# A change to a kernel

A Trainium2 kernel in Tile. Each change is traced through the code before it is run; then its result is given, and at the end why.

## The inputs

From the reference program:

~~~python
D_MODEL = 1024
BATCH = 1
SEQ = 512
DEPTH = 2
HEAD_DIM = 64
RET_HEADS = 4
DSA_HEADS = 4
DIL_HEADS = 8
RET_W = RET_HEADS * HEAD_DIM
DSA_W = DSA_HEADS * HEAD_DIM
DIL_W = DIL_HEADS * HEAD_DIM
D_MIX = RET_W + DSA_W + DIL_W
RET_CHUNK = 128
RET_ROPE_BASE = 10000.0
KV_LATENT = 128
IDX_HEADS = 8
IDX_DIM = 64
TOPK_MAX = 256
QUERY_BLOCK = 128
DIL_PATTERNS = ((128, 1), (512, 4), (2048, 16))
D_FF = 4 * D_MODEL
NORM_EPS = 1e-6
RET_COLS = 4 * RET_W
DSA_SIZES = (DSA_W, KV_LATENT, IDX_HEADS * IDX_DIM, IDX_DIM, IDX_HEADS)
DSA_COLS = sum(DSA_SIZES)
DIL_COLS = 3 * DIL_W
N_IN = RET_COLS + DSA_COLS + DIL_COLS
CHUNK = 64
Q_BLOCK = 128
FOX_HEADS = 8
FOX_HEAD_DIM = 64
FOX_WIDTH = FOX_HEADS * FOX_HEAD_DIM
POOL_WINDOWS = (2, 4, 8, 16)
POOL_GROUPS = len(POOL_WINDOWS)
POOL_WIDTH = D_MODEL - FOX_WIDTH
POOL_GROUP_DIM = POOL_WIDTH // POOL_GROUPS
EVEN_IN_WIDTH = 3 * FOX_WIDTH + FOX_HEADS + POOL_WIDTH
LRU_WIDTH = D_MODEL
LRU_HEADS = 4
CONV_WIDTH = 4
def setup_inputs(seed=0):
    out = dict(first_inputs(seed))
    for name, value in second_inputs(seed + 1).items():
        if name != "x":
            out[name + "_2"] = value
    return out
def setup_inputs(seed=0):
    import zlib
    import numpy as np
    out = dict(_drawn_inputs(seed))
    spreads = {}
    factors = {'ret_norm_w': 5.451,
     'dsa_kv_norm_w': 8.0,
     'od_conv_b_2': 3.669,
     'od_b_a_2': 56.383,
     'od_b_x_2': 23.049}
    for name, (base, spread) in spreads.items():
        noise = np.random.default_rng([zlib.crc32(name.encode()), seed]).standard_normal(out[name].shape)
        drawn = base * np.exp(spread * noise) if base else spread * noise
        out[name] = jnp.asarray(drawn.astype(out[name].dtype))
    for name, factor in factors.items():
        out[name] = (out[name] * factor).astype(out[name].dtype)
    return out
~~~

## The kernel

This version passes the check below. Parts that the changes do not touch are left out, as marked.

~~~python
import numpy as np
from contextlib import contextmanager
import concourse.bass as bass
import concourse.tile as tile
from concourse import mybir
from concourse._compat import with_exitstack
F = mybir.dt.float32
R = mybir.dt.float32r
B = mybir.dt.bfloat16
AF = mybir.ActivationFunctionType
OP = mybir.AluOpType
AX = mybir.AxisListType
S = 512
NB = 4
EPS = 1e-6
BIG = 1e30
TAKEN = -2e30
QOFF = [0, 128, 384, 768]
SOFF = [0, 512, 1024, 896]
TGROUPS = [[0], [1, 3], [2]]
_C = {}
_n = 0
# ... lines 23 to 25 left out
NCONST = _n
_V = {}
# ... lines 28 to 33 left out
NVEC = _n
def host_constants():
# ... lines 36 to 38 left out
    def put(name, v):
        o, w = _C[name]
        out[:, o:o + w] = v
    put("ident", np.eye(128))
    d = p + 384 - c
    mult = ((d >= 0) & (d <= 128)).astype(np.float64) + ((d >= 0) & (d % 4 == 0)) + ((d >= 0) & (d % 16 == 0))
    put("nlc", np.where(mult > 0, -np.log(np.maximum(mult, 1.0)), BIG))
    put("causal", np.where(d >= 0, 0.0, BIG))
    half = 32
    inv = np.float32(10000.0) ** (-np.arange(half, dtype=np.float32) / np.float32(half))
    ang = (np.arange(S, dtype=np.float32)[:, None] * inv.astype(np.float32)[None, :]).astype(np.float32)
    cos, sin = np.cos(ang).T, np.sin(ang).T
# ... lines 51 to 61 left out
    rc = np.zeros((128, 4, 16))
    for g, w in enumerate((2, 4, 8, 16)):
        rc[:, g, :] = 1.0 / np.minimum(np.arange(1, 17), w)
    put("rcount", rc.reshape(128, 64))
    return out, np.stack(tables).astype(np.float32), np.stack(decay).astype(np.float32)
def host_arrays(inp):
    g = {k: np.asarray(v) for k, v in inp.items()}
    out = {}
    def fm(w):
        k, n = w.shape
        return np.ascontiguousarray(
            w.reshape(k // 128, 128, n // 128, 128).transpose(2, 1, 0, 3).reshape(n // 128, 128, k))
    def tm(w):
        n = w.shape[1]
        return np.ascontiguousarray(w.reshape(2, 4, 128, n).transpose(0, 2, 1, 3).reshape(2, 128, 4 * n))
    def halves(w):
        return np.ascontiguousarray(
            w.reshape(2, 4, 128, 4, 2, 128).transpose(0, 3, 2, 4, 1, 5).reshape(2, 4, 128, 1024))
    out["x"] = np.ascontiguousarray(g["x"][0].T)
    out["const"], out["tables"], out["decay"] = host_constants()
    def feat(v):
        return v.reshape(-1, 128).T
    vec = np.zeros((128, NVEC), np.float32)
    def put(name, v):
        o, w = _V[name]
        vec[:, o:o + w] = v
    put("attn_norm", feat(g["attn_norm_w"]))
    put("mlp_norm", feat(g["mlp_norm_w"]))
    put("final_norm", feat(g["final_norm_w"]))
    put("ret_norm", feat(g["ret_norm_w"]))
    put("kv_norm", feat(g["dsa_kv_norm_w"]))
    for n in ("mix_pre", "mix_post", "ffn_pre", "ffn_post"):
        put(n, feat(g[n + "_g_2"]))
    put("pool_scale", feat(g["ev_pool_scale_2"]))
    put("conv_w", feat(g["od_conv_w_2"]))
    put("conv_b", feat(g["od_conv_b_2"]))
    put("b_a", feat(g["od_b_a_2"]))
    put("b_x", feat(g["od_b_x_2"]))
    put("lam", feat(g["od_lam_2"]))
    put("b_f", np.broadcast_to(np.tile(g["ev_b_f_2"].reshape(-1), 4)[None], (128, 32)))
    out["vec"] = vec
    w = g["w_in"]
    o = [0, 256, 512, 768, 1024, 1280, 1408, 1920, 1984, 1992, 2504, 3016, 3528]
    (rq, rk, rv, rg, dq, ckv, qi, ki, wi, lq, lk, lv) = [w[:, :, a:b] for a, b in zip(o[:-1], o[1:])]
    fmcols = np.concatenate([ki, ki, qi, ckv, dq, rq, rk, rg, lq, lk], axis=2)
    out["w1fm"] = np.stack([fm(fmcols[l]) for l in range(2)])
    rvw = np.concatenate([rv, wi], axis=2)
    out["w1ret"] = np.stack([tm(rvw[l]) for l in range(2)])
    out["w1dil"] = np.stack([np.stack([tm(lv[l][:, :256]), tm(lv[l][:, 256:])]) for l in range(2)])
    out["w1kv"] = np.concatenate([g["dsa_w_uk"], g["dsa_w_uv"]], axis=2)
    wo = g["w_out"]
    out["w1out"] = np.stack([fm(np.concatenate([wo[l, :256], wo[l, 512:]])) for l in range(2)])
    out["w1dsa"] = np.stack([fm(wo[l, 256:512]).reshape(2, 4, 128, 256).transpose(0, 2, 1, 3).reshape(2, 128, 1024)
                             for l in range(2)])
    out["w1up"] = np.stack([fm(g["w_up"][l]) for l in range(2)])
    out["w1down"] = np.stack([np.stack([fm(g["w_down"][l][1024 * i:1024 * i + 1024]) for i in range(4)])
                              for l in range(2)])
    e = g["ev_w_in_2"][0]
    q, k, v, f, u = e[:, :512], e[:, 512:1024], e[:, 1024:1536], e[:, 1536:1544], e[:, 1544:]
    out["evfm"] = fm(np.concatenate([q, k, u], axis=1))
    out["evv0"] = tm(np.concatenate([v[:, :256], f], axis=1))
    out["evv1"] = tm(v[:, 256:])
    out["evpool"] = np.ascontiguousarray(g["ev_pool_w_2"][0].transpose(1, 0, 2).reshape(128, 512))
    out["evout"] = halves(g["ev_w_out_2"][0])
    out["gate"] = np.stack([fm(g["ffn_w_gate_2"][l]) for l in range(2)])
    out["up"] = np.stack([fm(g["ffn_w_up_2"][l]) for l in range(2)])
    dn = g["ffn_w_down_2"]
    out["down012"] = np.stack([np.stack([fm(dn[l][768 * i:768 * i + 768]) for i in range(3)]) for l in range(2)])
    out["down3"] = np.stack([fm(dn[l][2304:]) for l in range(2)])
    out["odin"] = fm(g["od_w_in_2"][0])
    wa = g["od_w_a_2"][0].reshape(4, 2, 128, 2, 128).transpose(0, 2, 3, 1, 4).reshape(4, 128, 512)
    wx = g["od_w_x_2"][0].reshape(4, 2, 128, 2, 128).transpose(0, 2, 3, 1, 4).reshape(4, 128, 512)
    out["odgate"] = np.ascontiguousarray(np.concatenate([wa, wx], axis=2))
    out["odout"] = fm(g["od_w_out_2"][0])
    return out
class Net:
    def __init__(self, ctx, tc, I, out):
        self.tc, self.nc, self.I, self.out = tc, tc.nc, I, out
        nc = self.nc
        P = lambda name, bufs: ctx.enter_context(tc.tile_pool(name=name, bufs=bufs))
        PS = lambda name, bufs: ctx.enter_context(tc.tile_pool(name=name, bufs=bufs, space=bass.MemoryType.PSUM))
        self.cp = P("const", 1)
        self.wp = P("weights", 3)
        self.xp = P("normed", 8)
        self.tp = P("temps", 4)
        self.sp = P("small", 4)
        self.mm_ps = PS("mm", 4)
        self.st_ps = PS("st", 3)
        self.av_ps = PS("av", 1)
        self.uid = 0
        self.bg = None
        self.later = []
        self.const = self.cp.tile([128, NCONST], F, name="const_sb")
        self.vec = self.cp.tile([128, NVEC], F, name="vec_sb")
        self.x = [self.cp.tile([128, S], F, name=f"x{c}") for c in range(8)]
        nc.scalar.dma_start(self.vec, I["vec"])
        self.identb = self.cp.tile([128, 128], B, name="identb")
        nc.vector.memset(self.identb, 0.0)
        zero = self.cp.tile([128, 128], R, name="zero")
        nc.vector.memset(zero.bitcast(F), 0.0)
        self.keep_warm(14, of=zero)
        self.early = [self.wp.tile([128, 1056], F, tag="raw", name=self.name("raw")) for _ in range(3)]
        for c in range(8):
            nc.sync.dma_start(self.x[c], I["x"][c * 128:(c + 1) * 128, :])
            if c in (0, 3):
                cols = slice(c // 3 * 512, c // 3 * 512 + 512)
                for i, raw in enumerate(self.early):
                    nc.sync.dma_start(raw[:, cols], I["w1fm"][0, i, :, cols])
        nc.sync.dma_start(self.const, I["const"])
        self.ones2 = self.cp.tile([128, 2], F, name="ones2")
        nc.vector.memset(self.ones2, 1.0)
        self.mhalf = self.cp.tile([128, 8], F, name="mhalf")
        nc.vector.memset(self.mhalf, -0.5)
        self.ident = self.c("ident")
        nc.vector.tensor_copy(self.identb, self.ident)
    def c(self, name, a=0, b=None):
        o, w = _C[name]
        return self.const[:, o + a:o + (w if b is None else b)]
    def v(self, name, a, b=None):
        o, _ = _V[name]
        return self.vec[:, o + a:o + (a + 1 if b is None else b)]
    def name(self, s):
        self.uid += 1
        return f"{s}_{self.uid}"
    @contextmanager
    def phase(self, **bufs):
        with self.tc.tile_pool(name=self.name("phase"), bufs=1, reuse_waits="tile") as pool:
            self.pool, self.bufs = pool, bufs
            yield
    def get(self, tag, width, dt=F):
        return self.pool.tile([128, width], dt, tag=tag, name=self.name(tag), bufs=self.bufs[tag])
    def act(self):
        t = self.get("act", 2 * S, R)
        return t[:, :S], t[:, S:]
    def normed(self):
        t = self.xp.tile([128, 2 * S], R, tag="xg", name=self.name("xg"))
        return t[:, :S], t[:, S:]
    def temp(self, tag="t", bufs=None, width=S):
        kw = {} if bufs is None else {"bufs": bufs}
        return self.tp.tile([128, width], F, tag=tag, name=self.name(tag), **kw)
    def small(self, w=4, tag="s", bufs=None):
        kw = {} if bufs is None else {"bufs": bufs}
        if w > 4:
            return self.pool.tile([128, w], F, tag=f"{tag}{w}", name=self.name(tag), bufs=bufs or 2)
        return self.sp.tile([128, w], F, tag=f"{tag}{w}", name=self.name(tag), **kw)
    def mm_tile(self):
        return self.mm_ps.tile([128, S], F, tag="mm", name=self.name("mm"))
    def st_tile(self):
        return self.st_ps.tile([128, S], F, tag="st", name=self.name("st"))
    def av_tile(self):
        return self.av_ps.tile([128, S], F, tag="av", name=self.name("av"))
    def load(self, src, width):
        raw = self.wp.tile([128, 1056], F, tag="raw", name=self.name("raw"))
        self.nc.sync.dma_start(raw[:, :width], src)
        return raw
    def weights(self, src, width, low=None):
        nc = self.nc
        step = width // 2 if self.early else width
        raw = self.early.pop(0) if self.early else self.load(src, width)
        hi = self.wp.tile([128, 1056], R, tag="whi", name=self.name("whi"))
        lo = self.wp.tile([128, 1056], R, tag="wlo", name=self.name("wlo"))
        for a in range(0, width, step):
            sl = slice(a, a + step)
            nc.scalar.activation(hi[:, sl], raw[:, sl], AF.Copy)
            (low or nc.gpsimd).tensor_sub(lo[:, sl], raw[:, sl], hi[:, sl].bitcast(F))
        return hi, lo
    def split(self, t, low=None, to=None):
        nc = self.nc
        hi, lo = to or self.act()
        nc.scalar.activation(hi, t, AF.Copy)
        (low or nc.vector).tensor_sub(lo, t, hi.bitcast(F))
        return hi, lo
    def stacked(self, t, low=None):
        nc = self.nc
        ab = self.act()
        for h, s in enumerate(ab):
            own, other = slice(64 * h, 64 * h + 64), slice(64 - 64 * h, 128 - 64 * h)
            nc.scalar.activation(s[own], t[own], AF.Copy)
            (low or nc.vector).tensor_sub(s[other], t[own], s[own].bitcast(F))
        return ab
    def doubled(self, t, low=None):
        nc = self.nc
        ab, lo = self.act(), [self.get("lo", S, R) for _ in range(2)]
        for h, s in enumerate(ab):
            own, other = slice(64 * h, 64 * h + 64), slice(64 - 64 * h, 128 - 64 * h)
            nc.gpsimd.memset(lo[h][other].bitcast(F), 0.0)
            nc.scalar.activation(s[own], t[own], AF.Copy)
            nc.scalar.activation(s[other], t[own], AF.Copy)
            (low or nc.vector).tensor_sub(lo[h][own], t[own], s[own].bitcast(F))
        return ab, lo
    def head_product(self, ps, hh, stacked, rows, doubled, cols, last=True):
        mm = self.nc.tensor.matmul
        a, (b, lo) = stacked[hh], doubled
        mm(ps, a[:, rows], b[hh][:, cols], start=True, stop=False, skip_group_check=True)
        self.last_mm = mm(ps, a[:, rows], lo[hh][:, cols], start=False, stop=last, skip_group_check=True)
    def split_scaled(self, x, g, to=None):
        nc = self.nc
        hi, lo = to or self.act()
        nc.scalar.activation(hi, x, AF.Copy, scale=g)
        self.last_low = nc.vector.scalar_tensor_tensor(lo, x, g, hi.bitcast(F), op0=OP.mult, op1=OP.subtract)
        return hi, lo
    def mm3(self, ps, w, a, first, last):
        mm = self.nc.tensor.matmul
        mm(ps, w[0], a[0], start=first, stop=False, skip_group_check=True)
        mm(ps, w[0], a[1], start=False, stop=False, skip_group_check=True)
        self.last_mm = mm(ps, w[1], a[0], start=False, stop=last, skip_group_check=True)
    def fm_tile(self, w, acts, off=0):
        return self.fm_tiles([(w, off)], acts)[0]
    def fm_tiles(self, ws, acts):
        ps = [self.mm_tile() for _ in ws]
        n = len(acts)
        together = max(n - 2, 0)
        order = [(k, i) for k in range(together) for i in range(len(ws))]
        order += [(k, i) for i in range(len(ws)) for k in range(together, n)]
        for k, i in order:
            w, off = ws[i]
            sl = slice(off + k * 128, off + (k + 1) * 128)
            self.mm3(ps[i], (w[0][:, sl], w[1][:, sl]), acts[k], k == 0, k == n - 1)
            if i == len(ws) - 1 and k in (1, 4, 7):
                self.tick()
        self.catch_up()
        return ps
    def catch_up(self):
        for f in self.later:
            f()
        self.later = []
    def token_sums(self, x, g):
        nc, out = self.nc, []
        for k in range(4):
            b = [self.temp() for _ in range(2)]
            for i in range(2):
                nc.scalar.activation(b[i], x[k + 4 * i], AF.Copy, scale=g(k + 4 * i))
            (b11, b12), (b21, b22) = [(t[:, :256], t[:, 256:]) for t in b]
            f = self.get("sum", 2 * S)
            t1, t2, t3, t4 = [f[:, 256 * i:256 * i + 256] for i in range(4)]
            nc.gpsimd.tensor_sub(t1, b12, b11)
            nc.gpsimd.tensor_sub(t2, b22, t1)
            nc.gpsimd.tensor_sub(t3, b22, b12)
            nc.gpsimd.tensor_sub(t4, b21, t2)
            t = self.get("tok", 4 * S, R)
            hi, lo = t[:, :2 * S], t[:, 2 * S:]
            nc.scalar.activation(hi, f, AF.Copy)
            nc.vector.tensor_sub(lo, f, hi.bitcast(F))
            out.append((hi, lo))
        return out
    def pair_weights(self, src):
        nc = self.nc
        r0, r1 = (self.load(a, 1024) for a in src)
        (a11, a12), (a21, a22) = [(r[:, :S], r[:, S:2 * S]) for r in (r0, r1)]
        def parts(t, width, tags):
            pool = self.wp if tags[0] == "whi" else self.pool
            kw = {} if tags[0] == "whi" else {"bufs": self.bufs[tags[0]]}
            w = 1056 if tags[0] == "whi" else 1024
            hi, lo = (pool.tile([128, w], R, tag=tag, name=self.name(tag), **kw) for tag in tags)
            nc.scalar.activation(hi[:, :width], t, AF.Copy)
            nc.vector.tensor_sub(lo[:, :width], t, hi[:, :width].bitcast(F))
            return hi, lo
        a1 = parts(r0[:, :1024], 1024, ("whi", "wlo"))
        p, q = self.get("sum", 2 * S), self.get("sum", 2 * S)
        s1, s2, s3, s4 = p[:, :S], p[:, S:], q[:, :S], q[:, S:]
        nc.gpsimd.tensor_add(s1, a21, a22)
        nc.gpsimd.tensor_sub(s2, s1, a11)
        s12 = parts(p, 1024, ("shi", "slo"))
        nc.gpsimd.tensor_sub(s3, a11, a21)
        nc.gpsimd.tensor_sub(s4, a12, s2)
        s34 = parts(q, 1024, ("shi", "slo"))
        a2 = parts(a22, 512, ("whi", "wlo"))
        return a1, s12, s34, a2
    def seven(self, src, xg, tok, post):
        nc = self.nc
        a1, s12, s34, a2 = self.pair_weights(src)
        half = (slice(0, 256), slice(256, 512))
        def plain(j, i):
            return lambda k: tuple(part[:, half[i]] for part in xg[4 * j + k])
        def summed(i):
            return lambda k: tuple(part[:, 256 * i:256 * i + 256] for part in tok[k])
        def product(ps, w, j, b, first):
            for k in range(4):
                sl = slice(512 * j + 128 * k, 512 * j + 128 * k + 128)
                self.mm3(ps, (w[0][:, sl], w[1][:, sl]), b(k), first and k == 0, k == 3)
        p1, p2, p3 = (t[:, :256] for t in (self.mm_tile(), self.mm_tile(), self.st_tile()))
        r = self.get("r", 768)
        r1, r2, r3 = (r[:, 256 * i:256 * i + 256] for i in range(3))
        product(p1, a1, 0, plain(0, 0), True)
        product(p2, s12, 1, summed(1), True)
        product(p3, s12, 0, summed(0), True)
        nc.scalar.activation(r1, p1, AF.Copy)
        nc.vector.tensor_add(r2, p2, r1)
        yield
        t, u = self.temp(), self.temp()
        product(p1, a1, 1, plain(1, 0), False)
        product(p2, s34, 0, summed(2), False)
        nc.scalar.activation(t[:, half[0]], p1, AF.Copy)
        nc.vector.tensor_add(r3, p2, r1)
        nc.vector.tensor_add(u[:, half[1]], p3, r3)
        yield
        product(p2, a2, 0, summed(3), False)
        product(p3, s34, 1, plain(1, 1), False)
        nc.vector.tensor_add(u[:, half[0]], p2, r1)
        nc.vector.tensor_add(t[:, half[1]], p3, r2)
        post(t, u)
        yield
    def tm_half(self, ps, h, src, acts, width, low=None):
        if h == 0:
            ps = [self.mm_tile() for _ in range(NB)]
        w = self.weights(src, 4 * width, low)
        for tb in range(NB):
            ts = slice(tb * 128, (tb + 1) * 128)
            for k in range(4):
                sl = slice(k * width, (k + 1) * width)
                a = acts[4 * h + k]
                self.mm3(ps[tb][:, :width], (a[0][:, ts], a[1][:, ts]), (w[0][:, sl], w[1][:, sl]),
                         h == 0 and k == 0, h == 1 and k == 3)
        return ps
    def tm_tiles(self, srcs, acts, width, low=None):
        ps = self.tm_half(None, 0, srcs[0], acts, width, low)
        return enumerate(self.tm_half(ps, 1, srcs[1], acts, width))
    def tick(self):
        if self.bg is not None:
            next(self.bg, None)
    def after(self, inst, other):
        self.tc.add_manual_dep(inst.ins, other.ins.name, mybir.DependencyInfo(
            mybir.DependencyClass.NoSync, mybir.DependencyReason.DATA), reason="paced")
    def not_before(self, inst):
        self.after(inst, self.last_mm)
    def drain(self):
        if self.bg is not None:
            for _ in self.bg:
                pass
        self.bg = None
    def sumsq(self, chunks, g=None, acc=None, apart=False, eng=None):
        nc = self.nc
        acc = self.temp("acc", 1) if acc is None else acc
        accs = [acc]
        for i, t in enumerate(chunks):
            sq = acc if i == 0 else self.temp()
            if g is None:
                nc.scalar.activation(sq, t, AF.Square)
            else:
                nc.scalar.activation(sq, t, AF.Square, scale=g(i))
            if apart and i == len(chunks) - 1:
                accs.append(sq)
            elif i:
                (eng if eng and i <= 5 else nc.vector).tensor_add(acc, acc, sq)
        return accs
    def mean_sq(self, accs, dim, eps=EPS, warm=False):
        nc = self.nc
        ps = self.av_tile()
        for i, acc in enumerate(accs):
            for tb in range(NB):
                self.stat_mm = nc.tensor.matmul(
                    ps[:, 2 * tb:2 * tb + 2], acc[:, tb * 128:(tb + 1) * 128], self.ones2,
                    start=i == 0 and tb == 0, stop=i == len(accs) - 1, skip_group_check=True)
            if warm:
                self.keep_warm(7, self.stat_mm)
        var = self.small(4, "var")
        nc.vector.tensor_scalar(var, ps[:, 0:8:2], 1.0 / dim, eps, op0=OP.mult, op1=OP.add)
        return var
    def keep_warm(self, n, after=None, of=None):
        ps = self.st_tile()
        for _ in range(n):
            t = self.identb if of is None else of
            mm = self.nc.tensor.matmul(ps, t, t.unsqueeze(1).to_broadcast([128, 4, 128]),
                                       start=True, stop=True, skip_group_check=True)
            if after is not None:
                self.after(mm, after)
    def rsqrt(self, var):
        r = self.small(4, "rstd")
        self.nc.gpsimd.tensor_tensor(r, var, self.mhalf[:, 0:4], op=OP.pow)
        return r
    def spread_psum(self, r):
        nc = self.nc
        ps = self.av_tile()
        parts = [self.sp.tile([128, 4], B, tag=f"part{i}", name=self.name("part")) for i in range(3)]
        rest = self.small(4, "rest")
# ... lines 437 to 439 left out
        nc.vector.tensor_sub(parts[2], rest, parts[1])
        for i, b in enumerate(parts):
            for tb in range(NB):
                self.stat_mm = nc.tensor.matmul(
# ... lines 444 to 446 left out
    def spread(self, r):
        rb = self.temp("rb", 2)
        self.later.append(lambda: self.nc.scalar.activation(rb, self.spread_psum(r), AF.Copy))
        return rb
    def rstd(self, acc, dim):
        r = self.rsqrt(self.mean_sq(acc, dim))
        return r, self.spread(r)
    def values(self, n):
        return [self.get("v", NB * 512, R).rearrange("p (b h d) -> p b h d", b=NB, h=4) for _ in range(n)]
    def pair(self, v, i):
        return v[:, :, 2 * i:2 * i + 2]
    def put_values(self, v, tb, ps, r):
        nc = self.nc
        src = ps[:, 0:256].rearrange("p (h d) -> p h d", h=4)
        hi, lo = v[:, tb, :, 0:64], v[:, tb, :, 64:128]
        nc.scalar.activation(hi, src, AF.Copy, scale=r)
        nc.vector.scalar_tensor_tensor(lo, src, r, hi.bitcast(F), op0=OP.mult, op1=OP.subtract)
    def weighted_values(self, o, hh, pt, v):
        av = self.av_tile()
        mm = self.nc.tensor.matmul
        for sb in range(NB):
            sl = slice(SOFF[sb], SOFF[sb] + S - sb * 128)
            mm(av[:, sb * 128:], v[:, sb, hh], pt[0][:, sl], start=sb == 0, stop=sb == NB - 1,
               skip_group_check=True)
            self.last_mm = mm(av[0:64, sb * 128:], v[:, sb, hh, 0:64], pt[1][:, sl], start=False,
                              stop=sb == NB - 1, skip_group_check=True)
        o = o[64 * hh:64 * hh + 64]
        self.nc.scalar.activation(o, av[64:128], AF.Copy)
        self.nc.vector.tensor_add(o, o, av[0:64])
    def attend(self, pairs, fill):
        nc = self.nc
        got, heads = {}, {}
        def scores(h):
# ... lines 480 to 482 left out
            q, k, v, mask, extra, _ = got[p]
            pr = self.get("pr", 1280)
            mn, sm, rc = self.small(4, "mn"), self.small(4, "sm"), self.small(4, "rc")
            st = None if extra is None else extra(hh)
            for qb in range(NB):
# ... lines 488 to 495 left out
                nc.vector.tensor_tensor_reduce(sl, ps[:, :n], mask(qb), 1.0, 3e38, op0=OP.add, op1=OP.min,
                                               accum_out=mn[:, qb:qb + 1])
                nc.scalar.activation(sl, sl, AF.Exp, scale=-1.0, bias=mn[:, qb:qb + 1],
                                     accum_out=sm[:, qb:qb + 1])
            nc.vector.reciprocal(rc, sm)
            for qb in range(NB):
                sl = pr[:, QOFF[qb]:QOFF[qb] + (qb + 1) * 128]
                (nc.gpsimd if qb < 2 else nc.vector).tensor_scalar(sl, sl, rc[:, qb:qb + 1], None, op0=OP.mult)
            heads[h] = pr
        def transposed(h):
            pr = heads[h]
            ph, pl = self.get("ph", 1280, R), self.get("pl", 1280, R)
            for grp in TGROUPS:
                tr = self.st_tile()
# ... lines 510 to 515 left out
                sl = slice(SOFF[grp[0]], SOFF[grp[0]] + o)
                nc.scalar.activation(ph[:, sl], tr[:, :o], AF.Copy)
                nc.vector.tensor_sub(pl[:, sl], tr[:, :o], ph[:, sl].bitcast(F))
            heads[h] = (ph, pl)
        def weigh(h):
            p, hh = divmod(h, 2)
            if hh == 0:
                heads["o"] = self.get("o", S)
            self.weighted_values(heads["o"], hh, heads.pop(h), got[p][2])
            if hh == 1:
                got.pop(p)[5](heads.pop("o"))
# ... lines 527 to 538 left out
    def hybrid(self, l):
        with self.phase(act=10, lo=4, v=2, o=1, pr=2, ph=2, pl=2, score=1, gt=2):
            self.mixers(l)
        with self.phase(act=10, tok=4, sum=2, shi=3, slo=3, r=2):
            self.mlp(l)
    def mixers(self, l):
        nc, I = self.nc, self.I
        xg, rT, rb = self.pre_norm("attn_norm", l)
        def weights(i, low=None):
            return self.weights(I["w1fm"][l, i], 1024, low)
        def evac(ps, neg=False):
            t = self.temp()
            if neg:
                nc.vector.scalar_tensor_tensor(t, ps, -0.125, rb, op0=OP.mult, op1=OP.mult)
            else:
                nc.vector.tensor_mul(t, ps, rb)
            return t
        def proj(i, neg=False):
            return evac(self.fm_tile(weights(i), xg), neg)
# ... lines 558 to 563 left out
        for tb, ps in self.tm_tiles([I["w1ret"][l, h] for h in range(2)], xg, 264, nc.vector):
            nc.vector.tensor_scalar(wi[:, tb * 8:tb * 8 + 8], ps[:, 256:264], rT[:, tb:tb + 1],
                                    float(8.0 ** -0.5 * 64.0 ** -0.5), op0=OP.mult, op1=OP.mult)
            self.put_values(rv, tb, ps, rT[:, tb:tb + 1])
        score = self.get("score", 1152)
        soff = [None, 0, 256, 640]
        def index_scores(p):
            q = qi.pop(p)
            for hh in range(2):
                h = 2 * p + hh
                for qb in range(1, NB):
# ... lines 575 to 577 left out
                    self.head_product(ps[:, :n], hh, q, qs, ((ki[0], ki[0]), (ki[1], ki[1])), slice(0, n))
                    rl = self.temp()
                    nc.scalar.activation(rl[:, :n], ps[:, :n], AF.Relu)
                    sl = score[:, soff[qb]:soff[qb] + n]
# ... lines 582 to 595 left out
        def top_keys():
            for _ in range(16):
                for qb in range(1, NB):
                    sl = score[:, soff[qb]:soff[qb] + (qb + 1) * 128]
                    m8 = self.small(8, "m8")
                    first = nc.vector.max(m8, sl)
                    nc.vector.match_replace(sl, m8, sl, TAKEN)
                    self.not_before(first)
                    yield
            nc.vector.tensor_scalar(score, score, TAKEN, BIG, op0=OP.not_equal, op1=OP.mult)
            yield
        self.bg = top_keys()
        turn = self.get("pr", 1280)
        cosr, sinr = turn[:, :S], turn[:, S:2 * S]
        for i, t in enumerate((cosr, sinr)):
            self.not_before(nc.gpsimd.dma_start(t, I["tables"][i]))
            nc.gpsimd.tensor_mul(t, t, rb)
        def turned(i):
            ps = self.fm_tile(weights(i), xg)
            t = self.temp()
            for a in range(0, 128, 32):
                b = a ^ 32
                nc.scalar.activation(t[a:a + 32], ps[b:b + 32], AF.Copy)
            return ps, t
        def rotated(ps, t, scale=None):
            a = self.temp()
            nc.vector.scalar_tensor_tensor(a, ps, scale or 1.0, cosr, op0=OP.mult, op1=OP.mult)
            nc.vector.scalar_tensor_tensor(t, t, scale or 1.0, sinr, op0=OP.mult, op1=OP.mult)
            nc.vector.tensor_add(a, a, t)
            return self.stacked(a) if scale else self.doubled(a)
        mixed = {}
        def decayed(p, hh, rq, rk):
            ph, pl = self.get("ph", 1280, R), self.get("pl", 1280, R)
            dec = self.get("pr", 1280)
            nc.gpsimd.dma_start(dec, I["decay"][2 * p + hh])
            for grp in TGROUPS:
                ps = self.st_tile()
                w = 0
                for sb in grp:
# ... lines 635 to 637 left out
                    w += n
                t = self.temp()
                sl = slice(SOFF[grp[0]], SOFF[grp[0]] + w)
                nc.vector.tensor_mul(t[:, :w], ps[:, :w], dec[:, sl])
                self.split(t[:, :w], nc.gpsimd if w < 512 else nc.vector, to=(ph[:, sl], pl[:, sl]))
            return ph, pl
        def group_norm(o):
# ... lines 645 to 650 left out
            nc.vector.tensor_scalar(mu, mu, 1.0 / 64, None, op0=OP.mult)
            oc = self.temp()
            oc8 = oc.rearrange("p (g d) -> p g d", d=64)
            nc.vector.tensor_tensor(oc8, g8, mu.unsqueeze(2).to_broadcast([128, 8, 64]), op=OP.subtract)
            sq = self.temp()
            nc.scalar.activation(sq, oc, AF.Square)
            nc.vector.tensor_reduce(vr, sq.rearrange("p (g d) -> p g d", d=64), axis=AX.X, op=OP.add)
            nc.vector.tensor_scalar(vr, vr, 1.0 / 64, EPS, op0=OP.mult, op1=OP.add)
            nc.gpsimd.tensor_tensor(rs, vr, self.mhalf, op=OP.pow)
            nc.vector.tensor_tensor(oc8, oc8, rs.unsqueeze(2).to_broadcast([128, 8, 64]), op=OP.mult)
            return oc
        def gated(p, oc, gt):
            tr = self.st_tile()
            for tb in range(NB):
                nc.tensor.transpose(tr[:, tb * 128:(tb + 1) * 128], oc[:, tb * 128:(tb + 1) * 128], self.ident)
            nc.vector.scalar_tensor_tensor(gt, tr, self.v("ret_norm", 2 * l + p), gt, op0=OP.mult, op1=OP.mult)
            mixed["ret", p] = self.split(gt)
        def gate(p):
            gt = self.get("gt", S)
            nc.vector.tensor_mul(gt, self.fm_tile(weights(12 + p), xg), rb)
            nc.scalar.activation(gt, gt, AF.Silu)
            return gt
        lv, qk = [], []
        def put_dil_values(half, tiles):
            v = (va, vb)[half]
            for tb, ps in enumerate(tiles):
                self.put_values(v, tb, ps, rT[:, tb:tb + 1])
            lv.extend(self.pair(v, i) for i in range(2))
        def dil_qk(p):
            q = self.stacked(proj(14 + p, neg=True), nc.gpsimd)
            yield
            qk.append((q, self.doubled(proj(18 + p), nc.gpsimd)))
            yield
        tq, tk = turned(8), turned(10)
# ... lines 685 to 691 left out
        d1 = decayed(0, 1, rq, rk)
        o = self.get("o", S)
        self.weighted_values(o, 0, d0, self.pair(rv, 0))
        rk1 = rotated(*tk, 0.125)
# ... lines 696 to 701 left out
        d1 = decayed(1, 1, rq1, rk1)
        o = self.get("o", S)
        self.weighted_values(o, 0, d0, self.pair(rv, 1))
        next(first_qk)
# ... lines 706 to 712 left out
        def latent():
# ... lines 714 to 720 left out
            for p in range(2):
                ps = self.mm_tile()
                sl = slice(p * 128, (p + 1) * 128)
                self.mm3(ps, (wkh[:, sl], wkl[:, sl]), cg, True, True)
                t = self.temp()
                nc.vector.tensor_mul(t, ps, kb)
                dk.append(self.doubled(t))
# ... lines 728 to 753 left out
        def fill():
            next(more, None)
        def dsa_mask(qb):
            if qb == 0:
                return self.c("causal", 384)
            return score[:, soff[qb]:soff[qb] + (qb + 1) * 128]
        def into(*key):
            def put(o):
                mixed[key] = self.split(o)
            return put
        def dsa_pair(p):
            def got():
                self.drain()
                while len(dq) <= p or len(dv) <= p:
                    next(more)
                return dq[p], dk[p], dv[p], dsa_mask, None, into("dsa", p)
            return got
        def dil_pair(p):
            def got():
                while len(qk) <= p or len(lv) <= p:
                    next(more)
                return qk[p][0], qk[p][1], lv[p], lambda qb: self.c("nlc", 384 - 128 * qb), None, into("dil", p)
            return got
        self.attend([dil_pair(p) for p in range(4)] + [dsa_pair(p) for p in range(2)], fill)
        for _ in more:
# ... lines 779 to 785 left out
    def mlp(self, l):
        nc, I, x = self.nc, self.I, self.x
        xg, _, rb = self.pre_norm("mlp_norm", l)
        acts = {}
        def squared(j, ps):
            t = self.temp()
            nc.vector.scalar_tensor_tensor(t, ps, 0.0, rb, op0=OP.max, op1=OP.mult)
            nc.scalar.activation(t, t, AF.Square)
            acts[j] = self.split(t, nc.gpsimd)
        def up(js):
            for j, ps in zip(js, self.fm_tiles([(self.weights(I["w1up"][l, j], 1024, nc.vector), 0) for j in js], xg)):
                squared(j, ps)
        def both(j):
            def post(*tu):
                for i, t in enumerate(tu):
                    nc.vector.scalar_tensor_tensor(t, t, 0.0, rb, op0=OP.max, op1=OP.mult)
                    nc.scalar.activation(t, t, AF.Square)
                    acts[j + i] = self.split(t, nc.gpsimd)
            return self.seven([I["w1up"][l, j + i] for i in range(2)], xg, tok, post)
        def down(g, j):
            ps = self.fm_tile(self.weights(I["w1down"][l, g, j], 1024, nc.vector), [acts[8 * g + k] for k in range(8)])
            nc.vector.tensor_add(x[j], x[j], ps)
        left = []
        def pairs(js):
            for j in js:
                now = both(j)
                next(now)
                finish()
                next(now)
                left.append(now)
        def finish():
            while left:
                next(left.pop())
        up(range(3))
        tok = self.token_sums(x, lambda c: self.v("mlp_norm", 8 * l + c))
        up([3])
        pairs([4, 6])
        for g in range(4):
            if g < 3:
                pairs([8 * g + 8])
            down(g, 0)
            finish()
            for j in range(1, 8):
                down(g, j)
            if g < 2:
                pairs(range(8 * g + 10, 8 * g + 16, 2))
            elif g == 2:
                pairs([26, 28])
                up([30])
                finish()
                up([31])
    def out_half(self, src, acts, into=None):
        nc = self.nc
        for np_ in range(4):
            w = self.weights(src[np_], 1024)
            for j in range(2):
# ... lines 842 to 845 left out
                elif into[n] is None:
                    into[n] = self.get("m", S)
                    nc.scalar.activation(into[n], ps, AF.Copy)
                else:
                    nc.vector.tensor_add(into[n], into[n], ps)
                yield
    def final_norm(self):
# ... lines 853 to 855 left out
        fg = self.cp.tile([128, 8], F, name="fg")
        nc.vector.tensor_mul(fg, fw, g)
        xg = [self.split_scaled(self.x[c], fg[:, c:c + 1], self.normed()) for c in range(8)]
        v1 = self.mean_sq(self.sumsq(self.x), 1024)
        w2 = self.mean_sq(self.sumsq(self.x, lambda c: fw[:, c:c + 1], self.get("sg", S)), 1024, 0.0)
        r1 = self.rsqrt(v1)
        t = self.small(4, "w2")
        nc.vector.tensor_mul(t, r1, r1)
        nc.vector.tensor_mul(t, t, w2)
        nc.vector.tensor_scalar(t, t, EPS, None, op0=OP.add)
        r2 = self.rsqrt(t)
        rT = self.small(4, "rstd")
        nc.vector.tensor_mul(rT, r1, r2)
        rb = self.spread(rT)
        r1b = self.spread(r1)
        def normed():
            for c in range(8):
                nc.vector.scalar_tensor_tensor(self.x[c], self.x[c], fw[:, c:c + 1], r1b, op0=OP.mult, op1=OP.mult)
        return xg, rT, rb, normed
    def post_norm(self, m, name, l, then, last=False):
# ... lines 876 to 881 left out
        for c in range(8):
            mul = nc.vector.scalar_tensor_tensor(m[c], m[c], self.v(name, 8 * l + c), rb, op0=OP.mult, op1=OP.mult)
            eng = nc.gpsimd if last and c in (2, 4, 6) else nc.vector
            add = eng.tensor_add(self.x[c], self.x[c], m[c])
            order.append((mul, add, then(c)))
        if not last:
            prev = order[0][1]
            for (_, add, low), (mul, nxt, _) in zip(order, order[1:]):
                for inst in (mul, low, nxt):
                    self.after(inst, prev)
                    prev = inst
    def pre_norm(self, name, l):
        xg = [self.split_scaled(self.x[c], self.v(name, 8 * l + c), self.normed()) for c in range(8)]
        return (xg,) + self.rstd(self.sumsq(self.x), 1024)
    def post_pre_norm(self, m, post, pl, pre, l):
        xg = []
        def then(c):
            xg.append(self.split_scaled(self.x[c], self.v(pre, 8 * l + c), self.normed()))
            return self.last_low
        self.post_norm(m, post, pl, then)
        return (xg,) + self.rstd(self.sumsq(self.x, apart=True, eng=self.nc.gpsimd), 1024)
    def store(self, c):
        self.nc.sync.dma_start(self.out[c * 128:(c + 1) * 128, :], self.x[c])
    def even(self):
        with self.phase(act=6, lo=4, v=2, o=1, pr=2, ph=2, pl=2, m=8, sg=1, row=2):
            self.even_mixer()
    def even_mixer(self):
        nc, I = self.nc, self.I
        xg, rT, rb, norm_x = self.final_norm()
        def weights(i, low=None):
            return self.weights(I["evfm"][i], 1024, low)
        def evac(ps, neg=False):
            t = self.temp()
            if neg:
                nc.vector.scalar_tensor_tensor(t, ps, -0.125, rb, op0=OP.mult, op1=OP.mult)
            else:
                nc.vector.tensor_mul(t, ps, rb)
            return t
        def proj(i, neg=False):
            return evac(self.fm_tile(weights(i), xg), neg)
        one = self.ones2[:, 0:1].to_broadcast([128, S])
        def pooled(g, u):
            w = 2 << g
            cs = self.get("pr", 1280)[:, :S + 16]
            nc.vector.memset(cs[:, 0:16], 0.0)
            nc.vector.tensor_tensor_scan(cs[:, 16:], one, u, 0.0, op0=OP.mult, op1=OP.add)
            d = self.temp()
            nc.vector.tensor_sub(d, cs[:, 16:], cs[:, 16 - w:16 - w + S])
            h = self.small(16, "h", 2)
            nc.vector.tensor_mul(h, d[:, 0:16], self.c("rcount", g * 16, g * 16 + 16))
            nc.vector.tensor_sub(h, h, u[:, 0:16])
            nc.vector.scalar_tensor_tensor(d, d, 1.0 / w, u, op0=OP.mult, op1=OP.subtract)
            nc.vector.tensor_copy(d[:, 0:16], h)
            return self.split(d)
# ... lines 936 to 962 left out
        for tb in range(NB):
            nc.tensor.transpose(ps[0:8, tb * 128:(tb + 1) * 128], z[:, tb * 8:tb * 8 + 8], self.ident)
        lf = self.temp()
        nc.scalar.activation(lf[0:8], ps[0:8], AF.Copy)
        cum = self.temp()
        nc.vector.tensor_tensor_scan(cum[0:8], one[0:8], lf[0:8], 0.0, op0=OP.mult, op1=OP.add)
        mv, sg = self.get("row", S, R), self.get("sg", S)
        nc.gpsimd.memset(sg, 0.0)
        nc.vector.tensor_copy(mv, sg)
        nc.vector.tensor_copy(mv[0:8], one[0:8])
# ... lines 973 to 981 left out
        def make_qk(p):
            q = self.stacked(proj(p, neg=True))
            yield
            qk.append((q, self.doubled(proj(4 + p))))
        def others():
            outs = self.out_half(I["evout"][1], mixed[4:], m)
            yield from make_qk(0)
            for p in range(1, 4):
                yield from make_qk(p)
                yield
            yield from outs
        more = others()
        def pair(p):
            def extra(hh):
                st = self.get("row", S, R)
                h = 2 * p + hh
                nc.vector.tensor_scalar(st, sg, self.c("sel", h, h + 1), None, op0=OP.mult)
                return st, mv
            def put(o):
                mixed[p] = self.split(o)
            def got():
                while len(qk) <= p:
                    next(more)
                return qk[p][0], qk[p][1], lv[p], lambda qb: self.c("causal", 384 - 128 * qb), extra, put
            return got
        self.attend([pair(p) for p in range(4)], lambda: next(more, None))
        for _ in self.out_half(I["evout"][0], mixed[:4], m):
            pass
        self.normed_x = self.post_pre_norm(m, "mix_post", 0, "ffn_pre", 0)
    def log1pexp_neg_abs(self, z, w):
        nc = self.nc
        a, y, y2, s = (self.small(w, "lg", 4) for _ in range(4))
        nc.vector.scalar_tensor_tensor(a, z, -1.0, z, op0=OP.mult, op1=OP.max)
        nc.scalar.activation(a, a, AF.Tanh, scale=0.5)
        nc.vector.tensor_scalar(y, a, 3.0, None, op0=OP.add)
        nc.vector.reciprocal(y2, y)
# ... lines 1018 to 1026 left out
    def odd(self):
        with self.phase(act=8, gt=7, m=8, hs=8, gi=8, cs=2):
            self.odd_mixer()
    def odd_mixer(self):
        nc, I = self.nc, self.I
# ... lines 1032 to 1040 left out
        def conv(j, ps):
            xp = self.get("cs", S + 16)
            nc.vector.memset(xp[:, 13:16], 0.0)
            nc.vector.tensor_mul(xp[:, 16:], ps, rb)
            t = self.get("m", S)
            nc.scalar.activation(t, xp[:, 16:], AF.Identity, scale=self.v("conv_w", 24 + j),
                                 bias=self.v("conv_b", j))
            for k in range(3):
                nc.vector.scalar_tensor_tensor(t, xp[:, 13 + k:13 + k + S], self.v("conv_w", 8 * k + j), t,
                                               op0=OP.mult, op1=OP.add)
            y.append((t, self.split(t, nc.gpsimd)))
        def gates(hd):
            w = self.weights(I["odgate"][hd], 1024)
            acts = [y[2 * hd][1], y[2 * hd + 1][1]]
            for i in range(2):
                j = 2 * hd + i
                r, gi = self.get("hs", S), self.get("gi", S)
                ps = self.fm_tile(w, acts, off=256 * i)
                nc.scalar.activation(r, ps, AF.Sigmoid, bias=self.v("b_a", j))
                ps = self.fm_tile(w, acts, off=512 + 256 * i)
                nc.scalar.activation(gi, ps, AF.Sigmoid, bias=self.v("b_x", j))
                nc.gpsimd.tensor_mul(gi, gi, y[j][0])
                rs.append(r)
                gis.append(gi)
        def decay(j):
            a, r = y[j][0], rs[j]
            self.not_before(nc.scalar.activation(a, r, AF.Exp, scale=sp8[:, j:j + 1]))
            self.not_before(nc.scalar.activation(r, r, AF.Tanh, scale=sp4[:, j:j + 1]))
        def recur(j):
            a, r, gi = y[j][0], rs[j], gis[j]
            self.not_before(nc.scalar.activation(r, r, AF.Sqrt))
            nc.vector.scalar_tensor_tensor(r, a, 1.0, r, op0=OP.add, op1=OP.mult)
            nc.vector.tensor_mul(gi, gi, r)
            nc.vector.tensor_tensor_scan(r, a, gi, 0.0, op0=OP.mult, op1=OP.add)
        def gated(j):
            t = gt[j]
            self.not_before(nc.scalar.activation(t, t, AF.Gelu_apprx_tanh))
            nc.vector.tensor_mul(t, t, rs[j])
            acts.append(self.split(t))
        def win(j, low=nc.vector):
            return self.weights(I["odin"][j], 1024, low)
        def tile_in(j):
            return self.fm_tile(win(j), xg)
        gt, ahead = [], []
        def gate_tile():
            ps = self.fm_tile(ahead.pop(0) if ahead else win(len(gt)), xg)
            t = self.get("gt", S)
            nc.vector.tensor_mul(t, ps, rb)
            gt.append(t)
        first = [(self.weights(I["odin"][8 + j], 1024, nc.vector), 0) for j in range(3)]
        for j, ps in enumerate(self.fm_tiles(first, xg)):
            conv(j, ps)
        for j in range(3, 8):
# ... lines 1094 to 1101 left out
        for f, js in ((decay, range(4)), (decay, range(4, 8)), (recur, range(4)), (recur, range(4, 8)),
                      (gated, range(2)), (gated, range(2, 5)), (gated, range(5, 8))):
            gate_tile()
            while len(ahead) < 2 and len(gt) + len(ahead) < 8:
                ahead.append(win(len(gt) + len(ahead), nc.gpsimd))
            for j in js:
                f(j)
        m = []
        for j in range(8):
            ps = self.fm_tile(self.weights(I["odout"][j], 1024), acts)
            t = self.get("m", S)
            nc.scalar.activation(t, ps, AF.Copy)
            m.append(t)
        self.normed_x = self.post_pre_norm(m, "mix_post", 1, "ffn_pre", 1)
    def ffn(self, l):
        with self.phase(act=8, m=8, tok=4, sum=2, shi=2, slo=2, r=2):
            self.swiglu(l)
    def swiglu(self, l):
        nc, I = self.nc, self.I
        xg, rT, rb = self.normed_x
        acts, m, left = {}, [], []
        def product(j, t, u):
            nc.scalar.activation(t, t, AF.Silu)
            nc.vector.tensor_mul(t, t, u)
            acts[j] = self.split(t, nc.gpsimd)
        def tile(ps):
            t = self.temp()
            nc.vector.tensor_mul(t, ps, rb)
            return t
        def plain(n, j):
            return self.weights(I[n][l, j], 1024, nc.vector), 0
        def both(j):
            def post(t, u):
                nc.vector.tensor_mul(t, t, rb)
                nc.vector.tensor_mul(u, u, rb)
                product(j, t, u)
            return self.seven([I[n][l, j] for n in ("gate", "up")], xg, tok, post)
        def pairs(js):
            for j in js:
                now = both(j)
                next(now)
                finish()
                next(now)
                left.append(now)
        def finish():
            while left:
                next(left.pop())
        def down(g, n, j):
            src = I["down012"][l, g, j] if g < 3 else I["down3"][l, j]
            ps = self.fm_tile(self.weights(src, n * 128, nc.vector), [acts[6 * g + k] for k in range(n)])
            if g == 0:
                t = self.get("m", S)
                nc.scalar.activation(t, ps, AF.Copy)
                m.append(t)
            else:
                nc.vector.tensor_add(m[j], m[j], ps)
# ... lines 1158 to 1161 left out
        pairs(range(2, 6))
        for g, n in enumerate((6, 6, 6, 4)):
            if g < 3:
                pairs([6 * g + 6])
# ... lines 1166 to 1181 left out
def tile_net(ctx, tc, I, out):
    net = Net(ctx, tc, I, out)
    net.hybrid(0)
    net.hybrid(1)
    net.even()
    net.ffn(0)
    net.odd()
    net.ffn(1)
def kernel(**inputs):
    import concourse.bacc as _bacc
    from concourse.bass_utils import run_bass_kernel_spmd as _run
    nc = _bacc.Bacc("TRN2", target_bir_lowering=False, num_devices=1, dynamic_dma_scratch_size=4096)
    arrays = host_arrays(inputs)
    I = {n: nc.dram_tensor(f"in_{n}", a.shape, F, kind="ExternalInput").ap() for n, a in arrays.items()}
    out = nc.dram_tensor("out_x", (1024, S), F, kind="ExternalOutput").ap()
    with tile.TileContext(nc) as tc:
        tile_net(tc, I, out)
    r = _run(nc, [{f"in_{n}": a for n, a in arrays.items()}], core_ids=[0])
    return np.ascontiguousarray(r.results[0]["out_x"].T)[None]
~~~

## The check

Each version is built for the chip and then run in the instruction-level simulator with its race detector on. The run must end, and the outputs must be finite and agree with the reference within bounds. A version can fail by a data race, a semaphore race, a deadlock, NaN or inf, wrong values, a read of memory that it has not written, or a refusal by the build. The simulator fills memory that was never written with NaN and refuses most reads of bytes that still belong to an earlier tile. Tile gives a tile its slot at its first write; tiles of one tag take their slots in the order in which the code first writes them, while other ready work may be reordered; a deadlock over slots is found when the kernel is built. The race detector takes semaphore waits and drains, with what follows from them, as order. Queue order serves between TensorE's matmuls and transposes, except in the row-tile case below; on another engine it does not order a compute instruction's write after an earlier compute instruction's read, whatever the distance. It also counts as data races, when nothing orders them, two engines on one PSUM bank and 32-partition quadrant, reads included; two matmuls from different row tiles of one tiling mode into one bank and quadrant; and two Pool instructions in which different Q7 cores both read or both write the same 16 partitions, the cores being counted from each operand's start partition. A wait on an engine's compute instruction covers its earlier compute instructions. Most reads of SBUF or PSUM bytes last written under another tensor's name are refused, padding included.

## Change 1, to the kernel above

~~~diff
--- before.py
+++ after.py
@@ -160,7 +160,7 @@
         zero = self.cp.tile([128, 128], R, name="zero")
         nc.vector.memset(zero.bitcast(F), 0.0)
         self.keep_warm(14, of=zero)
-        self.early = [self.wp.tile([128, 1056], F, tag="raw", name=self.name("raw")) for _ in range(3)]
+        self.early = [self.wp.tile([128, 1056], F, tag="raw", name=self.name("raw"), bufs=4) for _ in range(3)]
         for c in range(8):
             nc.sync.dma_start(self.x[c], I["x"][c * 128:(c + 1) * 128, :])
             if c in (0, 3):
@@ -211,7 +211,7 @@
     def av_tile(self):
         return self.av_ps.tile([128, S], F, tag="av", name=self.name("av"))
     def load(self, src, width):
-        raw = self.wp.tile([128, 1056], F, tag="raw", name=self.name("raw"))
+        raw = self.wp.tile([128, 1056], F, tag="raw", name=self.name("raw"), bufs=4)
         self.nc.sync.dma_start(raw[:, :width], src)
         return raw
     def weights(self, src, width, low=None):
@@ -222,7 +222,7 @@
         lo = self.wp.tile([128, 1056], R, tag="wlo", name=self.name("wlo"))
         for a in range(0, width, step):
             sl = slice(a, a + step)
-            nc.scalar.activation(hi[:, sl], raw[:, sl], AF.Copy)
+            self.last_high = nc.scalar.activation(hi[:, sl], raw[:, sl], AF.Copy)
             (low or nc.gpsimd).tensor_sub(lo[:, sl], raw[:, sl], hi[:, sl].bitcast(F))
         return hi, lo
     def split(self, t, low=None, to=None):
@@ -286,21 +286,22 @@
             f()
         self.later = []
     def token_sums(self, x, g):
-        nc, out = self.nc, []
+        nc, out, high = self.nc, [], self.last_high
+        stt = nc.gpsimd.scalar_tensor_tensor
         for k in range(4):
-            b = [self.temp() for _ in range(2)]
-            for i in range(2):
-                nc.scalar.activation(b[i], x[k + 4 * i], AF.Copy, scale=g(k + 4 * i))
-            (b11, b12), (b21, b22) = [(t[:, :256], t[:, 256:]) for t in b]
+            b1, g2 = self.temp("b1", 2), g(k + 4)
+            nc.scalar.activation(b1, x[k], AF.Copy, scale=g(k))
+            b11, b12 = b1[:, :256], b1[:, 256:]
+            x21, x22 = x[k + 4][:, :256], x[k + 4][:, 256:]
             f = self.get("sum", 2 * S)
             t1, t2, t3, t4 = [f[:, 256 * i:256 * i + 256] for i in range(4)]
             nc.gpsimd.tensor_sub(t1, b12, b11)
-            nc.gpsimd.tensor_sub(t2, b22, t1)
-            nc.gpsimd.tensor_sub(t3, b22, b12)
-            nc.gpsimd.tensor_sub(t4, b21, t2)
+            stt(t2, x22, g2, t1, op0=OP.mult, op1=OP.subtract)
+            stt(t4, x21, g2, t2, op0=OP.mult, op1=OP.subtract)
+            stt(t3, x22, g2, b12, op0=OP.mult, op1=OP.subtract)
             t = self.get("tok", 4 * S, R)
             hi, lo = t[:, :2 * S], t[:, 2 * S:]
-            nc.scalar.activation(hi, f, AF.Copy)
+            self.after(nc.scalar.activation(hi, f, AF.Copy), high)
             nc.vector.tensor_sub(lo, f, hi.bitcast(F))
             out.append((hi, lo))
         return out
@@ -340,25 +341,23 @@
                 sl = slice(512 * j + 128 * k, 512 * j + 128 * k + 128)
                 self.mm3(ps, (w[0][:, sl], w[1][:, sl]), b(k), first and k == 0, k == 3)
         p1, p2, p3 = (t[:, :256] for t in (self.mm_tile(), self.mm_tile(), self.st_tile()))
-        r = self.get("r", 768)
-        r1, r2, r3 = (r[:, 256 * i:256 * i + 256] for i in range(3))
+        r, t, u = self.get("r", 256), self.temp(), self.temp()
         product(p1, a1, 0, plain(0, 0), True)
         product(p2, s12, 1, summed(1), True)
         product(p3, s12, 0, summed(0), True)
-        nc.scalar.activation(r1, p1, AF.Copy)
-        nc.vector.tensor_add(r2, p2, r1)
+        nc.scalar.activation(r, p1, AF.Copy)
+        nc.vector.tensor_add(t[:, half[1]], p2, r)
         yield
-        t, u = self.temp(), self.temp()
         product(p1, a1, 1, plain(1, 0), False)
         product(p2, s34, 0, summed(2), False)
         nc.scalar.activation(t[:, half[0]], p1, AF.Copy)
-        nc.vector.tensor_add(r3, p2, r1)
-        nc.vector.tensor_add(u[:, half[1]], p3, r3)
+        nc.vector.tensor_add(u[:, half[1]], p2, r)
+        nc.vector.tensor_add(u[:, half[1]], p3, u[:, half[1]])
         yield
         product(p2, a2, 0, summed(3), False)
         product(p3, s34, 1, plain(1, 1), False)
-        nc.vector.tensor_add(u[:, half[0]], p2, r1)
-        nc.vector.tensor_add(t[:, half[1]], p3, r2)
+        nc.vector.tensor_add(u[:, half[0]], p2, r)
+        nc.vector.tensor_add(t[:, half[1]], p3, t[:, half[1]])
         post(t, u)
         yield
     def tm_half(self, ps, h, src, acts, width, low=None):
~~~

### Trace

1. The diff, hunk by hunk.
   - `self.early`: tag "raw" in pool `weights` gets `bufs=4` (was the pool's 3). A slot is 1056 fp32 = 4224 B per partition.
   - `load`: same tag, same `bufs=4`.
   - `weights`: stores the last ScalarE copy into `hi` as `self.last_high`.
   - `token_sums`: the two "t" temps become one temp of new tag "b1" (2 slots of 2048 B in pool `temps`). Three Pool subtractions become `scalar_tensor_tensor` reading `x[k + 4]` and `g2`, and a manual edge to `high` is added.
   - `seven`: "r" shrinks from 768 to 256 columns. Partial sums move into the halves of `t` and `u`, and PSUM tiles are unchanged.

2. "raw" slots. Are the two `bufs` values consistent? Both calls that create the tag pass `bufs=4`. Three early tiles take slots 0, 1, 2, the next load takes slot 3, and the fifth takes slot 0 after its readers release it. `weights` reads the halves 0:512 and 512:1024 of early tiles, and those two `dma_start` calls write exactly those columns. Later loads write `raw[:, :width]` and readers stay within `width`. Closed by those writes.

3. `last_high`. Is it set before `token_sums` reads it? In `mlp`, `up(range(3))` runs three `weights` calls first, so `high` is the copy for j=2. In `swiglu` the call lies in omitted lines, but `hybrid(0)` has set the attribute by then.
   Can the edge form a cycle? The constrained copy, `nc.scalar.activation(hi, f, AF.Copy)`, comes later in the code, and both are on ScalarE. The j=2 copy needs only its raw load and a "whi" slot of three, neither of which waits on "tok". No cycle.

4. `token_sums` values. Old: t1 = b12-b11, t2 = b22-t1, t3 = b22-b12, t4 = b21-t2. New, at k=0: `stt(t2, x22, g2, t1, op0=OP.mult, op1=OP.subtract)` gives x22·g2 - t1; t4 gives x21·g2 - t2; t3 gives x22·g2 - b12. These are the same quantities, with g2 = g(4). At k=3 the indices are x[3], x[7] and g(7). All four quarters of `f` are written before `hi` reads them. Operands are SBUF with a [128,1] scalar from `vec`, so GpSimd touches no PSUM. All start at partition 0, so each Q7 core keeps to its own 16 partitions: t2 reading t1 does not cross cores.

5. "b1" slots. Trip k=0 takes slot 0, k=1 slot 1, and k=2 slot 0 after the readers `t1` and `t3` of k=0. Those readers depend only on x, `vec` and "sum" slots. "sum" has 2 slots, freed by the hi and lo passes. It drains.

6. `seven`, values. First stage: `r` = p1, then `t[:, half[1]]` = p2 + r, formerly r2. Second: `t[:, half[0]]` = p1, `u[:, half[1]]` = p2 + r, then += p3, formerly p3 + r3. Third: `u[:, half[0]]` = p2 + r and `t[:, half[1]]` = p3 + the earlier sum. Equal to the old results. Each VectorE instruction has one PSUM input. The in-place adds name identical input and output ranges.

7. `seven`, slots of "t" (4). `t` is now first written before the first yield. In `pairs`, `next(now)` writes the new `t` while the preceding generator still holds `t` and `u`: 3 live. `finish()` then adds that older pair up and consumes it, and the second `next(now)` writes the new `u`: at most 4 live. With `up([30])` between, 28's pair plus one `squared` temp make 3. "r" keeps 2 slots, needed by at most two generators. Does the deferred second write to `u` invert first-write order? Previous t, previous u, new t, new u is the order in which they are first written. No deadlock.

8. Space. The net change is +4224 ("raw") + 4096 ("b1"), with 4096 back only where "r" exists. Does the `mlp` phase still fit? Bytes per partition after the change:
   - `weights`: raw 4×4224 + whi 3×4224 + wlo 3×4224 = 42240.
   - `normed`: 8×4096 = 32768.
   - `temps`: t 8192, acc 2048, rb 4096, b1 4096 = 18432.
   - `const`: x 16384, identb 256, zero 512, ones2, mhalf and fg 96 padded. Visible parts of `const_sb`: ident 128, nlc 512, causal 512, rcount 64, sel at least 8 = 1224 columns = 4896. `vec_sb` about 210 columns, 864 padded. Sum 23008.
   - `small`: var, rstd, rest, mn, sm, rc, w2 and three parts, 4 slots of 32 B each = 1280.
   - phase: act 10×4096 = 40960, tok 4×8192 = 32768, sum 8192, shi and slo 6×4096 = 24576, r 2×1024 = 2048. Sum 108544.
   Total: 42240 + 32768 + 18432 + 23008 + 1280 + 108544 = 226272.

9. The limit. The Trainium skill's SBUF page gives 224 KiB active per partition less the DMA-descriptor scratch, normally 16 KiB. Here `dynamic_dma_scratch_size=4096` is passed; read as that carveout, 229376 - 4096 = 225280 remains. Before the change the same sum was 222048, which fits with 3232 B to spare; the net growth of 4224 B exceeds that by 992 B.

10. Is step 8 sensitive to the omitted widths? With `small` unpadded (about 544 B) and `vec_sb` at 840, the sum is still about 225.4 thousand, just over 225280. The `swiglu` phase has act 32768, m 16384, tok 32768, sum 8192, shi and slo 16384, r 2048 = 108544, the same figure. The mixers phase, 107008 before small tiles, has no "r" saving and lands near 225000, almost at the limit.

11. Weighing. Values, ordering, slots and operands of the new code hold. The one fault found is space: the cut in "r" pays for "b1" but not for the fourth "raw" slot, and this would stop the build on every schedule. The uncertainty is the exact carveout and omitted widths, since the excess is under 1 KiB. Forecast: the build refuses for lack of SBUF. If it fits, the riskiest access is Pool's read of `x[k + 4]`, closed by x having been written before the phase.

Verdict before the run: the build refuses it (chance of passing: 42 in 100).

### Result

The version was refused by the build.

~~~text
ValueError: I-3311: Engine Pool is invalid for TensorScalarPtr instruction. Must be DVE. A scalar_tensor_tensor runs only on the Vector engine (DVE), and the compiler refuses the program. Use nc.vector.scalar_tensor_tensor
  line 1183, in tile_net: net.hybrid(0)
  line 542, in hybrid: self.mlp(l)
  line 819, in mlp: tok = self.token_sums(x, lambda c: self.v("mlp_norm", 8 * l + c))
  line 299, in token_sums: stt(t2, x22, g2, t1, op0=OP.mult, op1=OP.subtract)
~~~

## Trying a fix

The message says that `scalar_tensor_tensor` is invalid on engine Pool and must be on DVE. In `token_sums` the added line `stt = nc.gpsimd.scalar_tensor_tensor` binds it to Pool, and the build stops at the first use, t2, in `hybrid(0)`; t4 and t3 have the same slip. Step 4 checked their values and partitions, not whether Pool has the instruction. Rebinding `stt` to `nc.vector` cures all three and keeps the fused scaling that removed the second temp. Every other printed `scalar_tensor_tensor` is already on VectorE. Steps 8 and 9 also count 226272 bytes against a likely 225280, 992 too many. A repair must supply space as well: one "b1" slot frees 2048 bytes and keeps the fourth "raw" slot.

~~~diff
--- before.py
+++ after.py
@@ -288,7 +288,7 @@
     def token_sums(self, x, g):
         nc, out, high = self.nc, [], self.last_high
-        stt = nc.gpsimd.scalar_tensor_tensor
+        stt = nc.vector.scalar_tensor_tensor
         for k in range(4):
-            b1, g2 = self.temp("b1", 2), g(k + 4)
+            b1, g2 = self.temp("b1", 1), g(k + 4)
             nc.scalar.activation(b1, x[k], AF.Copy, scale=g(k))
             b11, b12 = b1[:, :256], b1[:, 256:]
~~~

VectorE accepts the three forms, whose operands all lie in SBUF and start at partition 0. Tile puts waits between Pool's t1 and VectorE's t2, and the single "b1" slot is rewritten only after t1 and t3 have read it, which needs no later tile. The space count falls to 224224, or about 222700 plus small tiles in the mixers phase. The remaining risk is an omitted width or a different carveout, and the longer life of `t` in `seven`. A pass is likelier than not. Chance of passing: 77 in 100.

The patched version passed the check.

The pass confirms `nc.vector` for the three calls; the patched version was not run on a chip. It cures the refusal, and the fused scaling stays. It gives up Pool for t2, t3 and t4 and one "b1" slot of overlap. No run tested that slot alone: "A repair must supply space as well" is not proven, and its count rests on guessed left-out widths.

## Why change 1 failed

The deciding rule comes from the message: the engine alone settles it, and operands, slots and values play no part. Before the change, `token_sums` scaled both inputs on ScalarE and gave Pool only `tensor_sub`, which the passing kernel shows that engine may run.

On a chip. The build refuses this version, so no program exists and nothing reaches a chip.

The trace in hindsight. The refusal was forecast, but from a wrong cause: space. Step 4 had the deciding line and cleared it with "GpSimd touches no PSUM"; PSUM was not the question. Step 11 repeats the gap: "Values, ordering, slots and operands of the new code hold" leaves out the engine.

Step 8's sums add up from their listed entries, but the left-out widths were guessed. Step 10's "about 225.4 thousand" is slightly low: 226272 - 736 - 24 is 225512, still over 225280. No run shows whether 226272 B overflows: the refusal named the engine, and the patched version, which keeps `bufs=4` on "raw", also drops one "b1" slot, for 224224 B by step 8's count. Its pass agrees with that count without confirming or refuting the overflow.

The refusal did not test the slot and value arguments of steps 2, 6 and 7; the pass of the patched version, which leaves those lines alone, is consistent with them. Step 5's two slots of "b1" were never run.

To carry over. When a change moves arithmetic onto Pool under a new operation, check that the operation itself is allowed on that engine, not only its operands; `scalar_tensor_tensor` is accepted on the Vector engine alone.
